# A change to a kernel

A Trainium2 kernel in Tile. Each change is traced through the code before it is run; then its result is given, and at the end why.

## The inputs

From the reference program:

~~~python
D_MODEL = 1024
BATCH = 1
SEQ = 1024
DEPTH = 1
DEC_BATCH = 1
DEC_SEQ = 64
PAST_LEN = 512
CHUNK = 64
EPS = 1e-6
D_PLE = 256
D_FF = 3072
FFN_CONV = 3
D_LRU = 512
LRU_HEADS = 8
LRU_HEAD_DIM = D_LRU // LRU_HEADS
LRU_CONV = 4
LRU_C = 8.0
GLA_HEADS = 4
GLA_DK = 64
GLA_DV = 128
GLA_KEY = GLA_HEADS * GLA_DK
GLA_VAL = GLA_HEADS * GLA_DV
GLA_RANK = 16
GLA_TAU = 16.0
SSD_HEADS = 8
SSD_HEAD_DIM = 64
SSD_INNER = SSD_HEADS * SSD_HEAD_DIM
SSD_GROUPS = 2
SSD_STATE = 128
SSD_CONV = 4
SSD_XBC = SSD_INNER + 2 * SSD_GROUPS * SSD_STATE
D_MIX = D_LRU + GLA_VAL + SSD_INNER
IN_WIDTHS = (D_LRU, D_LRU, GLA_KEY, GLA_KEY, GLA_VAL, GLA_VAL, GLA_RANK, SSD_INNER, SSD_XBC, SSD_HEADS)
D_IN = D_LRU * 2 + GLA_KEY * 2 + GLA_VAL * 2 + GLA_RANK + SSD_INNER + SSD_XBC + SSD_HEADS
kernel_name = "hybrid_streaming_encoder_step"
_first_inputs = setup_inputs
_narrow_inputs = setup_inputs
~~~

The reference program's inputs, by name, type and shape:

~~~text
x_prompt: float32 [1, 1024, 1024]
x_sample: float32 [1, 64, 1024]
state_lru_conv: float32 [1, 1, 3, 512]
state_lru_h: float32 [1, 1, 512]
state_gla: float32 [1, 1, 4, 64, 128]
state_ssd_conv: float32 [1, 1, 3, 1024]
state_ssd: float32 [1, 1, 8, 64, 128]
state_ffn_conv: float32 [1, 1, 2, 3072]
p_prompt: float32 [1, 1, 1024, 256]
p_sample: float32 [1, 1, 64, 256]
norm_mix: float32 [1, 1024]
w_in: float32 [1, 1024, 4120]
lru_conv_w: float32 [1, 4, 512]
lru_conv_b: float32 [1, 512]
lru_w_r: float32 [1, 8, 64, 64]
lru_b_r: float32 [1, 512]
lru_w_i: float32 [1, 8, 64, 64]
lru_b_i: float32 [1, 512]
lru_lambda: float32 [1, 512]
gla_w_lr: float32 [1, 16, 256]
gla_b_lr: float32 [1, 256]
gla_norm: float32 [1, 512]
ssd_conv_w: float32 [1, 4, 1024]
ssd_conv_b: float32 [1, 1024]
ssd_dt_bias: float32 [1, 8]
ssd_a_log: float32 [1, 8]
ssd_d: float32 [1, 8]
ssd_norm: float32 [1, 512]
w_out: float32 [1, 1536, 1024]
norm_ffn: float32 [1, 1024]
ffn_w_gate: float32 [1, 1024, 3072]
ffn_w_up: float32 [1, 1024, 3072]
ffn_conv_w: float32 [1, 3, 3072]
ffn_conv_b: float32 [1, 3072]
ffn_w_down: float32 [1, 3072, 1024]
norm_ple: float32 [1, 1024]
ple_w_gate: float32 [1, 1024, 1024]
ple_w_proj: float32 [1, 256, 1024]
norm_final: float32 [1024]
~~~

## The kernel

This version passes the check below. Parts that the changes do not touch are left out, as marked.

~~~python
import itertools
from contextlib import ExitStack
import concourse.bass as bass
import concourse.tile as tile
from concourse import mybir
from concourse.masks import make_identity
from concourse._compat import with_exitstack
F32 = mybir.dt.float32
F32R = mybir.dt.float32r
I32 = mybir.dt.int32
AF = mybir.ActivationFunctionType
OP = mybir.AluOpType
AX = mybir.AxisListType
PSUM = bass.MemoryType.PSUM
DRAM = bass.MemoryType.DRAM
D = 1024
KD = 8
EPS = 1e-6
CH = [(0, 384), (384, 384), (768, 320)]
NC = len(CH)
TOK = 1088
SEGS = [[(0, 384)], [(0, 384)], [(0, 256), (256, 64)]]
BLK = [(b // 3, (b % 3) * 128, 128) for b in range(8)] + [(2, 256, 64)]
FF = 3072
GF = 4
HF = 544
HI = 272
NP = 9
GP = 3
def f32(ap):
    return ap.bitcast(F32)
@with_exitstack
def trunk(ctx: ExitStack, tc: tile.TileContext, I, O):
    nc = tc.nc
    V, A, G, PE, SY = nc.vector, nc.scalar, nc.gpsimd, nc.tensor, nc.sync
    const = ctx.enter_context(tc.tile_pool(name="const", bufs=1))
    wpool = ctx.enter_context(tc.tile_pool(name="wpool", bufs=3))
    qst, xst, pst = ExitStack(), ExitStack(), ExitStack()
    xnq = qst.enter_context(tc.tile_pool(name="xnq", bufs=1))
    xnp = xst.enter_context(tc.tile_pool(name="xnp", bufs=1))
    mmp = pst.enter_context(tc.tile_pool(name="mmp", bufs=3, space=PSUM))
    smp = pst.enter_context(tc.tile_pool(name="smp", bufs=4, space=PSUM))
    smps = [smp]
    post = ExitStack()
    pop = post.enter_context(tc.tile_pool(name="pop", bufs=1, space=PSUM))
    mmps = [mmp]
    dram = ctx.enter_context(tc.tile_pool(name="dram", bufs=1, space=DRAM))
    mmn = itertools.count()
    def mm_tile():
        pool = mmps[next(mmn) % len(mmps)]
        return pool.tile([128, 512], F32, tag="mm", name="mm")
    def sm_tile():
        return smps[0].tile([128, 512], F32, tag="sm", name="sm")
    A.preload_act_table_set("sqrt_and_others")
    ident = const.tile([128, 128], F32, name="ident")
    make_identity(nc, ident)
    ones = const.tile([128, 128], F32, name="ones")
    G.memset(ones, 1.0)
    cmst = ExitStack()
    cm = cmst.enter_context(tc.tile_pool(name="cm", bufs=1, side="right"))
    tri = cm.tile([128, 128], F32, name="tri")
    G.affine_select(out=tri, in_=ones, pattern=[[1, 128]], compare_op=OP.is_ge, fill=0.0, base=0,
                    channel_multiplier=-1)
    cmask = cm.tile([128, 2, 64], I32, name="cmask")
# ... lines 65 to 67 left out
    eps = const.tile([128, 1], F32, name="eps")
    G.memset(eps, EPS)
    one = const.tile([128, 1], F32, name="one")
    G.memset(one, 1.0)
    par = {}
    def load_pack(i, pack, pool=const):
        n = sum(m for _, m in pack)
        rows = pool.tile([128, 128], F32, tag="rows", name="rows", bufs=1)
        cols = const.tile([128, n], F32, name=f"cols{i}")
# ... lines 77 to 83 left out
        ps = sm_tile()
        PE.transpose(ps[:, :n], rows[:n, :], ident[:n, :n])
        V.tensor_copy(cols, ps[:, :n])
    def start(gen):
        next(gen)
        return gen
    def end(gen):
        for _ in gen:
            pass
    wslots = {"pools": [wpool], "n": 0}
    def unit_load(ap):
        kt, cols = ap.shape[0] // 128, ap.shape[1]
        raw = wpool.tile([128, kt, cols], F32, tag="wr", name="wr", bufs=2)
        SY.dma_start(raw, ap.rearrange("(k p) n -> p k n", p=128))
        return raw
    def unit_split(raw):
        pool = wslots["pools"][wslots["n"] % len(wslots["pools"])]
        wslots["n"] += 1
        hi = pool.tile(list(raw.shape), F32R, tag="wh", name="wh")
        lo = pool.tile(list(raw.shape), F32R, tag="wl", name="wl")
        split(hi, lo, raw)
        return hi, lo
    def unit(ap):
        return unit_split(unit_load(ap))
    lanes = []
    def lane(gen):
        lanes.append([gen, 0])
        return gen
    def tick():
        for e in list(lanes):
            if e[1] > 0:
                e[1] -= 1
            else:
                try:
                    e[1] = next(e[0]) - 1
                except StopIteration:
                    lanes.remove(e)
    def finish(*gens):
        while any(not gens or e[0] in gens for e in lanes):
            tick()
    def mm3(out, terms):
        n = 3 * len(terms)
        every = 8 if n % 8 == 0 else 6
        k = 0
        for wh, wl, xh, xl in terms:
            for w, x in ((wh, xh), (wh, xl), (wl, xh)):
                PE.matmul(out, w, x, start=(k == 0), stop=(k == n - 1))
                k += 1
                if k % every == 0:
                    tick()
    def act_tiles(c):
        w = CH[c][1]
        h = xnp.tile([128, 4, w], F32R, tag=f"h{c}", name=f"h{c}")
        l = xnp.tile([128, 4, w], F32R, tag=f"l{c}", name=f"l{c}")
        return h, l
    def act_rows():
        hl = [xnq.tile([128, 4, TOK], F32R, tag=n, name=n) for n in ("qh", "ql")]
        return [tuple(t[:, :, t0:t0 + w] for t in hl) for t0, w in CH]
    def split(h, l, x):
        A.activation(h, x, AF.Copy)
        V.tensor_sub(l, x, f32(h))
    def feat_terms(u, xs, m, nk, k0=0):
        hi, lo = u
        r = []
        for k in range(nk):
            h, l = xs[(k0 + k) // 4]
            r.append((hi[:, k, m * 128:(m + 1) * 128], lo[:, k, m * 128:(m + 1) * 128],
                      h[:, (k0 + k) % 4, :], l[:, (k0 + k) % 4, :]))
        return r
    def sumsq(pool, c, tot, k, x, scratch=None):
        w = CH[c][1]
        if k == 0:
            if pool is not None:
                tot = pool.tile([128, w], F32, tag=f"nr_t{c}", name="nr_t")
            A.activation(tot, x, AF.Square)
        else:
            sq = sm_tile()[:, :w] if scratch is None else scratch
            A.activation(sq, x, AF.Square)
            V.tensor_add(tot, tot, sq)
        return tot
    def rstd(c, tot, dim):
        w = CH[c][1]
        ps = sm_tile()
        PE.matmul(ps[:, :w], ones, tot, start=True, stop=True)
        A.activation(tot, ps[:, :w], AF.Sqrt, bias=eps, scale=1.0 / dim)
        V.reciprocal(tot, tot)
        return tot
    xsp = [dram.tile([128, KD, w], F32, name=f"xsp{c}") for c, (t0, w) in enumerate(CH)]
    def tokens(name, b):
        lead = "a b t d -> (a b t) d" if name == "p" else "b t d -> (b t) d"
        if b < 8:
            return I[name + "_prompt"].rearrange(lead)[b * 128:(b + 1) * 128, :]
        return I[name + "_sample"].rearrange(lead)
    xn = [list(p) for p in zip([act_tiles(c) for c in range(NC)], act_rows())]
    ypool, p0st = ExitStack(), ExitStack()
    yq = ypool.enter_context(tc.tile_pool(name="yq", bufs=1))
    p0 = p0st.enter_context(tc.tile_pool(name="ph0", bufs=2))
    end(load_pack(0, [("norm_mix", 8)], p0))
    xts = {}
    def xload(b):
        L = BLK[b][2]
        xts[b] = p0.tile([128, D], F32, tag="xt", name="xt", bufs=4)
        SY.dma_start(xts[b][:L, :], tokens("x", b))
    def xblock(b):
        c, off, L = BLK[b]
        sl = slice(off, off + L)
        xt = xts.pop(b)
        x = p0.tile([128, KD, 128], F32, tag="x", name="x", bufs=3)
        sq = x.rearrange("p k t -> p (k t)")
        ss = p0.tile([128, 1], F32, tag="ss", name="ss")
        if b in (0, 2):
            V.scalar_tensor_tensor(sq[:L], xt[:L], 1.0, xt[:L], op0=OP.mult, op1=OP.mult, accum_out=ss[:L])
        else:
            A.activation(sq[:L], xt[:L], AF.Square, accum_out=ss[:L])
        A.activation(ss[:L], ss[:L], AF.Sqrt, bias=eps[:L], scale=1.0 / D)
        V.reciprocal(ss[:L], ss[:L])
        yield 1
# ... lines 201 to 203 left out
        for q in range(2):
            ps = mm_tile() if c == 0 and q else sm_tile()
            for k in range(4):
                PE.transpose(ps[:, k * 128:k * 128 + L], xt[:L, (4 * q + k) * 128:(4 * q + k + 1) * 128],
# ... lines 208 to 210 left out
        rb = p0.tile([128, 128], F32, tag="rb", name="rb")
        A.activation(rb[:, :L], pr[:, :L], AF.Copy)
        for q, ps in enumerate(pss):
            t = p0.tile([128, 4, 128], F32, tag="xg", name="xg", bufs=4)
# ... lines 215 to 220 left out
        for q, ps in enumerate(pss):
            A.activation(x[:, 4 * q:4 * q + 4, :L], ps.rearrange("p (k t) -> p k t", k=4)[:, :, :L], AF.Copy)
        A.dma_start(xsp[c][:, :, sl], x[:, :, :L])
    def xchunk(c):
        bs = [b for b in range(9) if BLK[b][0] == c]
        for b in bs:
            yield from xblock(b)
            if b + 3 in range(6, 9):
                xload(b + 3)
            yield 1
    W = I["w_in"][0]
# ... lines 232 to 235 left out
    outp = yq.tile([128, 80], F32, name="outp")
    qk = [yq.tile([128, 4, w], F32, name=f"qk{c}") for c, (t0, w) in enumerate(CH)]
    lr = yq.tile([80, 384], F32, name="lr")
    dtm = yq.tile([128, 9, 8], F32, name="dtm")
    G.memset(dtm, 0.0)
    swst = ExitStack()
    sw = swst.enter_context(tc.tile_pool(name="sw", bufs=1))
    smw = sw.tile([128, KD, 40], F32, name="smw")
    smh = sw.tile([128, KD, 104], F32R, name="smh")
# ... lines 245 to 252 left out
    def proj(u, c):
        ps = mm_tile()
        mm3(ps[:, :CH[c][1]], feat_terms(u, xn[c], 0, KD))
        return ps
    def qk_in(i, u=None):
        if u is None:
            u = unit(W[:, 1024 + 128 * i:1152 + 128 * i])
        for c in range(NC):
            A.activation(qk[c][:, i, :], proj(u, c)[:, :CH[c][1]], AF.Copy)
            yield c
    def lrdt_in():
        for c, (t0, w) in enumerate(CH):
# ... lines 265 to 271 left out
            dr = sw.tile([40, w], F32, tag="dr", name="dr", bufs=2)
            A.activation(dr, ps[:40, :w], AF.Copy)
            V.tensor_add(lr[32 * c:32 * c + 16, :w], dr[:16, :], ps[64:80, :w])
            V.tensor_add(dr[32:40, :], dr[32:40, :], ps[96:104, :w])
            lane(dt_turn(c, dr))
            yield c
    def dt_turn(c, dr):
        yield 3
        for b in range(9):
            bc, off, L = BLK[b]
            if bc == c:
                ps = sm_tile()
                PE.transpose(ps[:L, :8], dr[32:40, off:off + L], ident[32:40, 32:40])
                V.tensor_copy(dtm[:L, b, :], ps[:L, :8])
    def xchunks():
        for c in (1, 2):
            xl = lane(xchunk(c))
            yield c
            finish(xl)
        yield NC
    def run(*units):
        for _ in zip(*units):
            pass
# ... lines 295 to 300 left out
    def softplus(x, u, z, s):
        A.activation(u, x, AF.Abs)
        A.activation(u, u, AF.Exp, scale=-1.0)
        V.tensor_scalar(z, u, 2.0, None, op0=OP.add)
        V.reciprocal(z, z)
# ... lines 306 to 312 left out
        V.tensor_scalar(x, x, 0.0, None, op0=OP.max)
        V.scalar_tensor_tensor(x, s, 2.0, x, op0=OP.mult, op1=OP.add)
    scw = const.tile([128, 32], F32, name="scw")
    scb = const.tile([128, 8], F32, name="scb")
    gnh, brh, bih, c4, c4m, *spl = [const.tile([128, 4], F32, name=n) for n in (
        "gnh", "brh", "bih", "c4", "c4m", "spl_u", "spl_z", "spl_s")]
    def parameters():
        yield 12
        end(pack1)
        for t, nm in ((scw, "ssd_conv_w"), (scb, "ssd_conv_b"), (gnh, "gla_norm"), (brh, "lru_b_r"), (bih, "lru_b_i")):
            V.tensor_scalar(t, par[nm], 0.5, None, op0=OP.mult)
        yield 1
        V.tensor_scalar(c4, par["lru_lambda"], -1.0, None, op0=OP.mult)
        softplus(c4, *spl)
        V.tensor_scalar(c4, c4, 2.0, None, op0=OP.mult)
        V.tensor_scalar(c4m, c4, -2.0, None, op0=OP.mult)
# ... lines 329 to 334 left out
    mx = mixst.enter_context(tc.tile_pool(name="mx", bufs=1, side="right", reuse_waits="tile"))
    ysp = [dram.tile([128, 4, w], F32, name=f"ysp{c}") for c, (t0, w) in enumerate(CH)]
    lst = ExitStack()
    lp = lst.enter_context(tc.tile_pool(name="lp", bufs=1, side="right", reuse_waits="tile"))
    hsp = [dram.tile([128, 4, w], F32, name=f"hsp{c}") for c, (t0, w) in enumerate(CH)]
    bd = {}
    for nm in ("lru_w_r", "lru_w_i"):
        t = lp.tile([128, 4, 128], F32, name=nm + "_bd")
# ... lines 343 to 347 left out
    def padded(pool, tag, c, width, ps, prev, state, bufs):
        w = CH[c][1]
        pd = width - 1
        raw = pool.tile([128, w + 2 * pd], F32, tag=tag, name=tag, bufs=bufs)
        if c == 0:
            G.memset(raw[:, 0:pd], 0.0)
        else:
            G.tensor_copy(raw[:, 0:pd], prev)
        starts = []
        o = 0
        for i, (s, n) in enumerate(SEGS[c]):
            if i:
                G.tensor_copy(raw[:, o:o + pd], state)
            A.activation(raw[:, o + pd:o + pd + n], ps[:, s:s + n], AF.Copy)
            starts.append(o)
            o += pd + n
        return raw, starts
    def conv(out, raw, starts, c, width, wcol, bias):
        for (s, n), o in zip(SEGS[c], starts):
            A.activation(out[:, s:s + n], raw[:, o:o + n], AF.Identity, bias=bias, scale=wcol(0))
            for j in range(1, width):
                V.scalar_tensor_tensor(out[:, s:s + n], raw[:, o + j:o + j + n], wcol(j), out[:, s:s + n],
                                       op0=OP.mult, op1=OP.add)
    def tails(raw, starts, c, pd, dst_p, dst_s):
        if c == NC - 1:
            for (s, n), o, dst in zip(SEGS[c], starts, (dst_p, dst_s)):
                G.tensor_copy(dst, raw[:, o + n:o + n + pd])
    hprev = {}
    def lru(t):
        u = unit(W[:, 128 * t:128 * t + 128])
        prev = None
        for c, (t0, w) in enumerate(CH):
            ps = proj(u, c)
            raw, st = padded(lp, "lraw", c, 4, ps, prev, par["state_lru_conv"][:, t::4], 2)
            prev = raw[:, 384:387] if c < 2 else None
            tails(raw, st, c, 3, outp[:, t:t + 9:4], outp[:, 12 + t:12 + t + 9:4])
            xc = lp.tile([128, w], F32, tag="l_xc", name="l_xc", bufs=3)
# ... lines 385 to 388 left out
    def lru_rest(t, c, xc):
# ... lines 390 to 396 left out
        s = lp.tile([128, w], F32, tag="l_s", name="l_s", bufs=2)
        ig = lp.tile([128, w], F32, tag="l_i", name="l_i", bufs=2)
        rc = lp.tile([128, w], F32, tag="l_r", name="l_r", bufs=2)
        a = lp.tile([128, w], F32, tag="l_a", name="l_a", bufs=2)
        A.activation(s, pr[:, :w], AF.Tanh, bias=brh[:, t:t + 1], scale=0.5)
        A.activation(ig, pi[:, :w], AF.Tanh, bias=bih[:, t:t + 1], scale=0.5)
        A.activation(rc, s, AF.Exp, bias=c4m[:, t:t + 1], scale=c4m[:, t:t + 1])
        A.activation(s, s, AF.Tanh, bias=c4[:, t:t + 1], scale=c4[:, t:t + 1])
        yield 2
        V.scalar_tensor_tensor(ig, ig, 1.0, xc, op0=OP.add, op1=OP.mult)
        V.scalar_tensor_tensor(a, rc, 1.0, s, op0=OP.add, op1=OP.mult)
        V.tensor_scalar(a, a, -1.0, 1.0, op0=OP.mult, op1=OP.add)
        A.activation(s, s, AF.Sqrt)
        yield 1
        V.scalar_tensor_tensor(rc, rc, 1.0, s, op0=OP.add, op1=OP.mult)
        V.scalar_tensor_tensor(ig, ig, 0.5, rc, op0=OP.mult, op1=OP.mult)
        hh = lp.tile([128, w], F32, tag="l_h", name="l_h", bufs=3)
        for i, (o, n) in enumerate(SEGS[c]):
            init = par["state_lru_h"][:, t:t + 1] if i else (0.0 if c == 0 else hprev[t])
            V.tensor_tensor_scan(hh[:, o:o + n], a[:, o:o + n], ig[:, o:o + n], init, op0=OP.mult, op1=OP.add)
        hprev[t] = hh[:, 383:384] if c < 2 else None
        if c == NC - 1:
            G.tensor_copy(outp[:, 24 + t:25 + t], hh[:, 255:256])
            G.tensor_copy(outp[:, 28 + t:29 + t], hh[:, 319:320])
        SY.dma_start(hsp[c][:, t, :], hh)
    def ssd_tiles(tag):
        return [mx.tile([128, 2, w], F32, tag=f"{tag}{c}", name=f"{tag}{c}") for c, (t0, w) in enumerate(CH)]
    def ssd_in(ti, dst, m):
        u = unit(W[:, 3088 + 128 * ti:3216 + 128 * ti])
        prev = None
        for c, (t0, w) in enumerate(CH):
            ps = proj(u, c)
            raw, st = padded(mx, "raw", c, 4, ps, prev, par["state_ssd_conv"][:, ti::8], 2)
            if c < NC - 1:
                prev = mx.tile([128, 3], F32, tag="halo", name="halo", bufs=4)
# ... lines 432 to 435 left out
            th = mx.tile([128, w], F32, tag="th", name="th")
# ... lines 437 to 439 left out
    def ssd_group(g, xs, bc):
        S = None
        hs = slice(4 * g, 4 * g + 4)
        def decays(b):
            cb = ms.tile([128, 4, 128], F32, tag="s_cb", name="s_cb", bufs=2)
            SY.dma_start(cb, bass.AP(tensor=cumd.tensor, offset=cumd.offset + (b * 8 + 4 * g) * 128,
                                     ap=[[0, 128], [128, 4], [1, 128]]))
            return cb
        nextcb = decays(0)
        yield 3
        for b, (c, off, L) in enumerate(BLK):
            sl = slice(off, off + L)
            X = xs[c]
            cb = nextcb
            if b == 8:
# ... lines 455 to 457 left out
                S = ms.tile([128, 4, 64], F32, tag="s_S", name="s_S", bufs=2)
# ... lines 459 to 465 left out
            dc = ms.tile([128, 4, 128], F32, tag="s_dc", name="s_dc")
# ... lines 467 to 470 left out
            xd = ms.tile([128, 4, 64], F32, tag="s_xd", name="s_xd")
            V.tensor_mul(xd[:L], ps[:L, :256].rearrange("p (h e) -> p h e", h=4),
                         dtm[:L, b, hs, None].to_broadcast([L, 4, 64]))
            bt = ms.tile([128, 128], F32, tag="s_bt", name="s_bt")
            if S is not None:
                A.activation(cb[:, :, :L], cb[:, :, :L], AF.Exp)
            A.activation(bt[:L], ps[:L, 256:384], AF.Copy)
            A.activation(dc[:L, :, :L], dc[:L, :, :L], AF.Exp)
            xw = ms.tile([128, 4, 64], F32, tag="s_xw", name="s_xw")
# ... lines 480 to 495 left out
            if b == 7:
                s0 = ms.tile([128, 2, 128], F32, tag="s_s0", name="s_s0")
# ... lines 498 to 500 left out
            Sn = ms.tile([128, 4, 64], F32, tag="s_S", name="s_S", bufs=2)
            if S is None:
                V.tensor_copy(Sn, pd3)
            else:
                V.tensor_mul(Sn, S, elast[:, b, hs, None].to_broadcast([128, 4, 64]))
                V.tensor_add(Sn, Sn, pd3)
            S = Sn
# ... lines 508 to 513 left out
            if b >= 7:
# ... lines 515 to 518 left out
                so = ms.tile([128, 2, 128], F32, tag="s_xw", name="s_so")
                A.activation(so.rearrange("p t s -> p (t s)"), ps[:, :256], AF.Copy)
                dst = O["p_ssd" if b == 7 else "s_ssd"][0, 0, 4 * g:4 * g + 4].rearrange(
                    "(t h) p s -> (h p) t s", t=2)
                SY.dma_start(dst, so)
    wlr = cm.tile([80, 256], F32, name="wlr")
    for c in range(NC):
        SY.dma_start(wlr[32 * c:32 * c + 16, :], I["gla_w_lr"][0])
    pack2 = start(load_pack(2, [("norm_ffn", 8), ("norm_ple", 8), ("ffn_conv_b", 24), ("state_ffn_conv", 48)]))
# ... lines 528 to 536 left out
    sd = sdst.enter_context(tc.tile_pool(name="sd", bufs=1, reuse_waits="tile"))
    dcol = const.tile([128, 4], F32, name="dcol")
# ... lines 539 to 542 left out
    dtb = sd.tile([128, 8], F32, name="dtb")
    nea = sd.tile([128, 8], F32, name="nea")
# ... lines 545 to 550 left out
    softplus(dtm, *[sd.tile([128, 9, 8], F32, name=f"spd{i}") for i in range(3)])
    dA = mx.tile([128, 9, 8], F32, name="dA")
    V.tensor_mul(dA, dtm, rb(nea))
    G.memset(dA[64:128, 8, :], 0.0)
    cum = mx.tile([128, 9, 8], F32, name="cum")
    wend = mx.tile([128, 9, 8], F32, name="wend")
    elast = mx.tile([128, 9, 8], F32, name="elast")
    ps = sm_tile()
    PE.matmul(ps[:, :72], tri, dA.rearrange("p b h -> p (b h)"), start=True, stop=True)
    V.tensor_copy(cum.rearrange("p b h -> p (b h)"), ps[:, :72])
    ps = sm_tile()
# ... lines 562 to 565 left out
    ps = sm_tile()
    PE.transpose(ps[:72, :128], cum.rearrange("p b h -> p (b h)"), ident)
    cumT = sd.tile([72, 128], F32, name="cumT")
    V.tensor_copy(cumT, ps[:72, :128])
    cumd = dram.tile([72, 128], F32, name="cumd")
# ... lines 571 to 580 left out
    yp = ypool.enter_context(tc.tile_pool(name="yp", bufs=1, reuse_waits="tile"))
    msst = ExitStack()
    ms = msst.enter_context(tc.tile_pool(name="ms", bufs=1, reuse_waits="tile"))
# ... lines 584 to 586 left out
    vp = vst.enter_context(tc.tile_pool(name="vp", bufs=1, reuse_waits="tile"))
    vb = [vp.tile([128, 512], F32, name=f"vb{b}") for b in range(9)]
    def values():
        for hf in range(2):
            us = [unit(W[512 * q:512 * q + 512, 1536 + 256 * hf:1792 + 256 * hf]) for q in range(2)]
            for b, (c, off, L) in enumerate(BLK):
                ps = mm_tile()
                terms = []
                for k in range(KD):
                    h, l = xn[c][k // 4]
                    u = us[k // 4]
                    terms.append((h[:, k % 4, off:off + L], l[:, k % 4, off:off + L], u[0][:, k % 4, :],
                                  u[1][:, k % 4, :]))
                mm3(ps[:L, :256], terms)
                A.activation(vb[b][:L, 256 * hf:256 * hf + 256], ps[:L, :256], AF.Copy)
    gst = ExitStack()
    gp = gst.enter_context(tc.tile_pool(name="gp", bufs=1, side="right", reuse_waits="tile"))
    NS = 2
    Sg = []
    for i in range(NS):
        t = gp.tile([128, 2, 2, 128], F32, name=f"Sg{i}")
# ... lines 608 to 610 left out
    for i in range(2):
        t = gp.tile([128, 4, 128], F32, name=f"gsT{i}")
        G.memset(t, 0.0)
        sT.append(t)
    dec = [gp.tile([128, 2, 6], F32, name=f"dec{c}") for c in range(NC)]
    ki = {}
    def gla_gate(c):
        t0, w = CH[c]
        n = w // 64
        ki[c] = gp.tile([128, 2, w], F32, tag="ki", name=f"ki{c}", bufs=2)
        for t in range(2):
            ps = sm_tile()
            r = slice(32 * c, 32 * c + 16)
            PE.matmul(ps[:, :w], wlr[r, t * 128:(t + 1) * 128], lr[r, :w], start=True, stop=True)
            yield 1
            b = par["gla_b_lr"][:, t:t + 1]
            e = gp.tile([128, w], F32, tag="g_e", name="g_e")
            a = gp.tile([128, w], F32, tag="g_a", name="g_a")
            cu = gp.tile([128, w], F32, tag="g_c", name="g_c")
            tc.keep_in_program_order(A.preload_act_table_set("natural_log_exp_and_others"))
            A.activation(e, ps[:, :w], AF.Abs, bias=b)
            V.tensor_scalar(a, ps[:, :w], b, 0.0, op0=OP.add, op1=OP.min)
            A.activation(e, e, AF.Exp, scale=-1.0)
            A.activation(e, e, AF.Ln, bias=one)
            yield 1
            V.tensor_sub(a, a, e)
# ... lines 637 to 641 left out
            yield 1
            A.activation(e, cu, AF.Exp, scale=1.0 / 16)
            V.scalar_tensor_tensor(qk[c][:, t, :], qk[c][:, t, :], 0.125, e, op0=OP.mult, op1=OP.mult)
            G.tensor_copy(dec[c][:, t, :n], e3[:, :, 63])
            V.tensor_sub(a3, c3[:, :, 63:64].to_broadcast([128, n, 64]), c3)
            A.activation(a, a, AF.Exp, scale=1.0 / 16)
            A.activation(cu, cu, AF.Exp, scale=-1.0 / 16)
            yield 1
            V.tensor_mul(ki[c][:, t, :], qk[c][:, 2 + t, :], cu)
            V.tensor_mul(qk[c][:, 2 + t, :], qk[c][:, 2 + t, :], a)
    gstate = {"i": 0, "first": True}
    def gla_block(b):
        c, off, L = BLK[b]
        ncc = L // 64
        if b == 8:
# ... lines 657 to 662 left out
        Q, KK, v = qk[c], ki[c], vb[b]
        sl = slice(off, off + L)
        ps = sm_tile()
        for t in range(2):
# ... lines 667 to 670 left out
        for s in range(2):
            ps = sm_tile()
            pss.append(ps)
            for t in range(2):
                for cc in range(ncc):
                    o = off + 64 * cc
                    PE.matmul(ps[64 * cc:64 * cc + 64, t * 64:t * 64 + 64], KK[64 * s:64 * s + 64, t, o:o + 64],
                              Q[64 * s:64 * s + 64, t, o:o + 64], start=True, stop=True)
        yield 1
        ke = gp.tile([128, 256], F32, tag="g_ke", name="g_ke", bufs=2)
        A.activation(ke[:L, :], pk[:L, :256], AF.Copy)
        for s, ps in enumerate(pss):
            for cc in range(ncc):
                r = slice(64 * cc, 64 * cc + 64)
                V.copy_predicated(st[r, s::2, r], cmask[r], ps[r, :128].rearrange("p (t i) -> p t i", t=2))
        yield 1
        po = pop.tile([128, 512], F32, tag="po", name="po")
# ... lines 688 to 690 left out
        for cc in range(ncc):
            S = Sg[gstate["i"]]
            r = slice(64 * cc, 64 * cc + 64)
            if not gstate["first"]:
                for t in range(2):
                    PE.matmul(po[r, t * 256:(t + 1) * 256], Q[:, t, off + 64 * cc:off + 64 * cc + 64],
                              S[:, t].rearrange("p s e -> p (s e)"), start=False, stop=True,
                              skip_group_check=True)
# ... lines 699 to 706 left out
            Sn = Sg[i]
            g = (off + 64 * cc) // 64
            for s in range(2):
                q = slice(64 * s, 64 * s + 64)
                if gstate["first"]:
                    V.tensor_copy(Sn[q, :, s, :], pd[q, :256].rearrange("p (t e) -> p t e", t=2))
                else:
                    for t in range(2):
                        V.scalar_tensor_tensor(Sn[q, t, s, :], S[q, t, s, :], dec[c][q, t, g:g + 1],
# ... lines 716 to 719 left out
        if b >= 7:
            dst = O["p_gla" if b == 7 else "s_gla"][0, 0]
            S = Sg[gstate["i"]]
            for s in range(2):
                SY.dma_start(dst[s::2].rearrange("h k e -> k h e"), S[64 * s:64 * s + 64, :, s, :])
        outs.append(lane(gla_out(Q, sl, L, po)))
    def gla_out(Q, sl, L, po):
        on = gp.tile([128, 4, 128], F32, tag="g_on", name="g_on", bufs=2)
        p3 = po.rearrange("p (h e) -> p h e", h=4)
        A.activation(on[:L], p3[:L], AF.Square)
        ss = gp.tile([128, 4], F32, tag="g_ss", name="g_ss", bufs=2)
        V.reduce_sum(ss[:L], on[:L], axis=AX.X)
        yield 1
        A.activation(ss[:L], ss[:L], AF.Sqrt, bias=eps[:L], scale=1.0 / 128)
        V.reciprocal(ss[:L], ss[:L])
        V.tensor_mul(on[:L], p3[:L], ss[:L, :, None].to_broadcast([L, 4, 128]))
# ... lines 736 to 739 left out
        yield 1
        A.activation(Q[:, :, sl], pt.rearrange("p (h e) -> p h e", h=4)[:, :, :L], AF.Copy)
    gated, done, outs = [], [], []
    def gla_gates():
        for c in range(NC):
            while c == 2 and 0 not in done:
                yield 1
            yield from gla_gate(c)
            yield 1
            gated.append(c)
    def gla():
        for c in range(NC):
            while not vready or c not in gated:
                yield 1
            for b in range(9):
                if BLK[b][0] == c:
                    yield from gla_block(b)
            done.append(c)
    def gate(col, apply, after=None):
        for t in range(4):
            u = unit(W[:, col + 128 * t:col + 128 * t + 128])
            for c in range(NC):
                apply(proj(u, c), c, t)
                if after is not None:
                    after(c, t)
    def gate_b(ps, c, t):
        w = CH[c][1]
        th = yp.tile([128, w], F32, tag="gth", name="gth", bufs=2)
        A.activation(th, ps[:, :w], AF.Tanh, scale=0.5)
        V.scalar_tensor_tensor(th, th, 1.0, ps[:, :w], op0=OP.add, op1=OP.mult)
        V.scalar_tensor_tensor(qk[c][:, t, :], qk[c][:, t, :], gnh[:, t:t + 1], th, op0=OP.mult, op1=OP.mult)
    yad = [dram.tile([128, 4, w], F32, name=f"yad{c}") for c, (t0, w) in enumerate(CH)]
    def gate_a(ps, c, t):
        w = CH[c][1]
        th = yp.tile([128, w], F32, tag="gth", name="gth", bufs=2)
        y = yp.tile([128, w], F32, tag="gy", name="gy", bufs=2)
        SY.dma_start(y, hsp[c][:, t, :])
        A.activation(th, ps[:, :w], AF.Gelu_apprx_tanh)
        V.tensor_mul(y, y, th)
        SY.dma_start(yad[c][:, t, :], y)
    def gate_c(ps, c, t):
        w = CH[c][1]
        th = yp.tile([128, w], F32, tag="gth", name="gth", bufs=2)
        y = yc[c][:, t, :]
        SY.dma_start(y, ysp[c][:, t, :])
        A.activation(th, ps[:, :w], AF.Tanh, scale=0.5)
        V.scalar_tensor_tensor(th, th, 1.0, ps[:, :w], op0=OP.add, op1=OP.mult)
        V.scalar_tensor_tensor(y, y, 0.5, th, op0=OP.mult, op1=OP.mult)
        xtot[c] = sumsq(nrm, c, xtot[c], t, y,
                        yp.tile([128, w], F32, tag="gy", name="gy", bufs=2) if t else None)
    def flush_outp():
        ps = sm_tile()
        PE.transpose(ps[:80, :128], outp, ident)
        ot = yq.tile([80, 128], F32, name="outpT")
        V.tensor_copy(ot, ps[:80, :128])
        r = 0
        for nm, n in (("p_lru_conv", 12), ("s_lru_conv", 12), ("p_lru_h", 4), ("s_lru_h", 4),
                      ("p_ssd_conv", 24), ("s_ssd_conv", 24)):
            dst = O[nm]
            SY.dma_start(bass.AP(tensor=dst.tensor, offset=dst.offset, ap=[[128, n], [1, 128]]), ot[r:r + n, :])
            r += n
# ... lines 801 to 819 left out
    mmps[:] = [mmp, mmp, mmp, pst.enter_context(tc.tile_pool(name="mmx", bufs=1, space=PSUM))]
# ... lines 821 to 827 left out
    xp = xst2.enter_context(tc.tile_pool(name="xp", bufs=1, side="right", reuse_waits="tile"))
    nrm = xst2.enter_context(tc.tile_pool(name="nrm", bufs=1, side="right", reuse_waits="tile"))
    ost = ExitStack()
    op = ost.enter_context(tc.tile_pool(name="op", bufs=1, side="right", reuse_waits="tile"))
    xtot = [None] * NC
    yc = [op.tile([128, 4, w], F32, name=f"yc{c}") for c, (t0, w) in enumerate(CH)]
    XK = [xp.tile([128, 4, TOK], F32, name=f"X{i}") for i in range(2)]
    xspill = dram.tile([128, KD, TOK], F32, name="xspill")
    hidd = dram.tile([128, FF // 128 - 2 * NP, TOK], F32, name="hidd")
    hq = {n: dram.tile([128, NP, HF], F32, name="hq_" + n) for n in ("b11", "t2", "t1", "b21", "t3", "b22", "t4")}
    ppd = dram.tile([128, KD, TOK], F32, name="ppd")
    WO = I["w_out"][0]
    bq = act_rows()
    ys = {"a": [], "b": bq, "c": []}
    def xv(c, m):
        t0, w = CH[c]
        return XK[m // 4][:, m % 4, t0:t0 + w]
    def to_parts(key, c, x):
        if key == "b":
            h, l = bq[c]
        else:
            h, l = act_tiles(c)
            ys[key].append((h, l))
        split(h, l, x)
    def between(c, t):
        t0, w = CH[c]
        if t == 1:
            for i in range(2):
                SY.dma_start(XK[i][:, :, t0:t0 + w], xsp[c][:, 4 * i:4 * i + 4, :])
        if t == 3:
            y = op.tile([128, 4, CH[c][1]], F32, tag="ya", name="ya")
            SY.dma_start(y, yad[c])
            to_parts("a", c, y)
            to_parts("b", c, qk[c])
    gate(2576, gate_c, between)
    def norm_c():
        for c in range(NC):
            tot = rstd(c, xtot[c], 512)
            yield 2
            for k in range(4):
                V.scalar_tensor_tensor(yc[c][:, k, :], yc[c][:, k, :], par["ssd_norm"][:, k:k + 1], tot,
                                       op0=OP.mult, op1=OP.mult)
                yield 1
    def acc(c, m, ps, last):
        w = CH[c][1]
        V.tensor_add(xv(c, m), xv(c, m), ps[:, :w])
        if last:
            xtot[c] = sumsq(nrm, c, xtot[c], m, xv(c, m))
            last(c, m)
    def add_proj(rows, ins, k, after=None, last=None):
        cols = 1024 // k
        nm = cols // 128
        nu = D // cols
        def one(u, c, q):
            for m in range(nm):
                ps = mm_tile()
                mm3(ps[:, :CH[c][1]], feat_terms(u, [ins[c]], m, k))
                acc(c, nm * q + m, ps, last)
        if after:
            us = [unit(rows[:, cols * q:cols * q + cols]) for q in range(nu)]
            for c in range(NC):
                for q in range(nu):
                    one(us[q], c, q)
                after(c)
        else:
            for q in range(nu):
                u = unit(rows[:, cols * q:cols * q + cols])
                for c in range(NC):
                    one(u, c, q)
    nc_lane = lane(norm_c())
    add_proj(WO[0:512], ys["a"], 4)
    finish(nc_lane)
    for c in range(NC):
        to_parts("c", c, yc[c])
    add_proj(WO[512:1024], ys["b"], 4)
# ... lines 903 to 905 left out
    ept = est.enter_context(tc.tile_pool(name="ept", bufs=1, reuse_waits="tile"))
    wx = est.enter_context(tc.tile_pool(name="wx", bufs=3, reuse_waits="tile"))
    pTt = [ept.tile([128, 2, TOK], F32R, name=n) for n in ("pTh", "pTl")]
    def embedding():
        pt8 = ept.tile([128, 8, 256], F32, name="pt8")
        pt1 = ept.tile([64, 256], F32, name="pt1")
# ... lines 912 to 914 left out
        yield 12
        for b, (c, off, L) in enumerate(BLK):
            pt = pt8[:, b, :] if b < 8 else pt1
            t0 = CH[c][0] + off
            ps = sm_tile()
            for k in range(2):
# ... lines 921 to 926 left out
    def norm_rows(c):
# ... lines 928 to 934 left out
        if c == 1:
            h, l = [xnq.tile([128, KD, HF], F32R, tag=n, name=n) for n in ("qh", "ql")]
# ... lines 937 to 940 left out
    def spill(c, m):
        t0, w = CH[c]
        if m % 2:
            SY.dma_start(xspill[:, m - 1:m + 1, t0:t0 + w], XK[m // 4][:, m % 4 - 1:m % 4 + 1, t0:t0 + w])
# ... lines 945 to 950 left out
    for q in range(2):
        u = unit(I["ple_w_proj"][0][:, 512 * q:512 * q + 512])
        for m in range(4):
            for c, (t0, w) in enumerate(CH):
                ps = mm_tile()
                mm3(ps[:, :w], feat_terms(u, [tuple(t[:, :, t0:t0 + w] for t in pTt)], m, 2))
                po = ept.tile([128, w], F32, tag="po", name="po", bufs=4)
                A.activation(po, ps[:, :w], AF.Copy)
                SY.dma_start(ppd[:, 4 * q + m, t0:t0 + w], po)
    finish()
# ... lines 961 to 964 left out
    rp1 = rst.enter_context(tc.tile_pool(name="rp1", bufs=1, reuse_waits="tile"))
    def half(name, pool):
        return tuple(pool.tile([128, 4, HF], F32R, name=name + n) for n in "hl")
    t1, t2 = [half(n, rp1) for n in ("t1", "t2")]
    rp2 = rst.enter_context(tc.tile_pool(name="rp2", bufs=1, reuse_waits="tile"))
    t3, b22, t4 = [half(n, rp2) for n in ("t3", "b22", "t4")]
    w2 = rst.enter_context(tc.tile_pool(name="w2", bufs=1, reuse_waits="tile"))
    WG, WU, WD = I["ffn_w_gate"][0], I["ffn_w_up"][0], I["ffn_w_down"][0]
    wslots["pools"] = [wpool]
    def quad_weights(ap, pool, cut):
# ... lines 975 to 978 left out
        s12 = pool.tile([128, 2 * n, 128], F32, tag="s12", name="s12")
# ... lines 980 to 982 left out
        be = unit_split(s12)
        s34 = pool.tile([128, 2 * n, 128], F32, tag="s34", name="s34")
# ... lines 985 to 988 left out
        de = tuple(pool.tile([128, n, 128], F32R, tag=t, name=t) for t in ("dh", "dl"))
# ... lines 990 to 993 left out
    def halves(t, i):
        return t[:, 4 * i:4 * i + 4, :]
    first = quad_weights(WG[:, 0:256], w2, halves)
    for a, n in ((0, 224), (224, 320)):
        s = slice(a, a + n)
        x11, x12 = XK[0][:, :, a:a + n], XK[0][:, :, HF + a:HF + a + n]
        x21, x22 = XK[1][:, :, a:a + n], XK[1][:, :, HF + a:HF + a + n]
# ... lines 1001 to 1010 left out
    qp = qpst.enter_context(tc.tile_pool(name="qp", bufs=1, space=PSUM, reuse_waits="tile"))
    smps[0] = qpst.enter_context(tc.tile_pool(name="smq", bufs=2, space=PSUM, reuse_waits="tile"))
    def prod(ps, w, x, new):
        for i in range(2):
            n, kt = 0, w[0].shape[1]
            for k in range(kt):
                for wt, xt in ((w[0], x[0]), (w[0], x[1]), (w[1], x[0])):
                    PE.matmul(ps[:, i, :HI], wt[:, k, :], xt[:, k, HI * i:HI * i + HI], start=new and n == 0,
                              stop=n == 3 * kt - 1, skip_group_check=True)
                    n += 1
    def quad_psum():
        t = [qp.tile([128, 2, 512], F32, tag=n, name=n) for n in ("qa", "qb", "qd")]
        return t + [x[:, :, :HI] for x in t]
    def by_halves(*ts):
        return [t.rearrange("p (i n) -> p i n", i=2) for t in ts]
    def quad(w, take11, places):
        A_, B_, D_, pa, pb, pd = quad_psum()
        o11, = by_halves(w2.tile([128, HF], F32, tag="o11", name="o11"))
        prod(A_, w["a11"], xq["b11"], True)
        A.activation(o11, pa, AF.Copy)
        yield
        o12, o21, o22 = by_halves(*places())
# ... lines 1033 to 1044 left out
    def to_g11(ps):
        A.activation(by_halves(raws[0][:, 2:2 + HF])[0], ps, AF.Copy)
    def gate_places():
        return raws[0][:, 2 + HF:], raws[1][:, 2:2 + HF], raws[1][:, 2 + HF:]
    first = start(quad(first, to_g11, gate_places))
    for a, n in ((0, 224), (224, 320)):
        s = slice(a, a + n)
        split(b22[0][:, :, s], b22[1][:, :, s], XK[1][:, :, HF + a:HF + a + n])
        split(t4[0][:, :, s], t4[1][:, :, s], XK[1][:, :, a:a + n])
    xst2.close()
    fop = ctx.enter_context(tc.tile_pool(name="fop", bufs=1, side="right", reuse_waits="tile"))
    frp = ctx.enter_context(tc.tile_pool(name="frp", bufs=2, side="right", reuse_waits="tile"))
    stp = ctx.enter_context(tc.tile_pool(name="stp", bufs=2, side="right", reuse_waits="tile"))
    fp = fst.enter_context(tc.tile_pool(name="fp", bufs=1, side="right", reuse_waits="tile"))
    fouts = fop.tile([128, 96], F32, name="fouts")
    def conv_rows(j, raw):
        wcol = lambda q: par["ffn_conv_w"][:, q * 24 + j:q * 24 + j + 1]
        bias = par["ffn_conv_b"][:, j:j + 1]
        G.tensor_copy(fouts[:, j:j + 25:24], raw[:, 1024:1026])
        G.tensor_copy(fouts[:, 48 + j:48 + j + 25:24], raw[:, TOK:TOK + 2])
        t = fp.tile([128, TOK], F32, tag="ft", name="ft", bufs=2)
        A.activation(t, raw[:, 0:TOK], AF.Identity, bias=bias, scale=wcol(0))
        for q in (1, 2):
            V.scalar_tensor_tensor(t, raw[:, q:q + TOK], wcol(q), t, op0=OP.mult, op1=OP.add)
        sx = fp.tile([128, 4], F32, tag="sx", name="sx", bufs=2)
        G.tensor_copy(sx[:, 0:2], par["state_ffn_conv"][:, j::24])
        G.tensor_copy(sx[:, 2:4], raw[:, 1026:1028])
        e = t[:, 1024:1026]
        V.tensor_scalar(e, sx[:, 0:2], wcol(0), bias, op0=OP.mult, op1=OP.add)
        for q in (1, 2):
            V.scalar_tensor_tensor(e, sx[:, q:q + 2], wcol(q), e, op0=OP.mult, op1=OP.add)
        A.activation(t, t, AF.Gelu_apprx_tanh)
        return t
    Lh, Rh = slice(0, HF), slice(HF, TOK)
    for p in range(FF // 256):
        cols = slice(256 * p, 256 * p + 256)
        raws = []
        for i in range(2):
            r = frp.tile([128, 2 + TOK], F32, tag="fraw", name="fraw")
            G.memset(r[:, 0:2], 0.0)
            raws.append(r)
        end(quad(quad_weights(WG[:, cols], w2, halves), to_g11, gate_places) if p else first)
        ts = [conv_rows(2 * p + i, raws[i]) for i in range(2)]
        u0 = fp.tile([128, HF], F32, tag="u0", name="u0")
        u1 = fp.tile([128, TOK], F32, tag="u1", name="u1")
        def to_u11(ps):
            t = ts[0][:, Lh].rearrange("p (i n) -> p i n", i=2)
            V.tensor_mul(t, t, ps)
# ... lines 1093 to 1107 left out
    ps = sm_tile()
    PE.transpose(ps[:96, :128], fouts, ident)
    fo = fp.tile([96, 128], F32, name="foutsT")
# ... lines 1111 to 1117 left out
    xp = ctx.enter_context(tc.tile_pool(name="xq", bufs=1, side="right", reuse_waits="tile"))
    XM = [xp.tile([128, TOK], F32, name=f"Xm{m}") for m in range(KD)]
    def x_load(q):
        for m in (2 * q, 2 * q + 1):
            SY.dma_start(XM[m], xspill[:, m, :])
    def xv(c, m):
        t0, w = CH[c]
        return XM[m][:, t0:t0 + w]
    dst_ = ExitStack()
    w3 = dst_.enter_context(tc.tile_pool(name="w3", bufs=1, reuse_waits="tile"))
    dp = dst_.enter_context(tc.tile_pool(name="dp", bufs=1, reuse_waits="tile"))
    Z = []
    for i in range(2):
        t = frp.tile([128, 2 + TOK], F32, tag="fraw", name="Z")
        Z += [t[:, Lh], t[:, Rh]]
    def inner(n):
        return tuple(dp.tile([128, GP, HF], F32R, tag=n + i, name=n + i) for i in "hl")
    def down_weights(g, q):
        return quad_weights(WD[256 * GP * g:256 * GP * (g + 1), 256 * q:256 * q + 256], w3, lambda t, i: t[:, i::2, :])
    for g in range(NP // GP):
        w = down_weights(g, 0)
        hs = {n: inner(n) for n in ("t1", "b21", "b11", "t2", "t3", "b22", "t4")}
        for n, src in hq.items():
            st = stp.tile([128, GP, HF], F32, tag="st", name="st")
            SY.dma_start(st, src[:, GP * g:GP * g + GP, :])
            split(hs[n][0], hs[n][1], st)
            if g == 0 and n == "t2":
                x_load(0)
        for q in range(4):
            if q:
                w = down_weights(g, q)
            if g == 0 and q < 3:
                x_load(q + 1)
            A_, B_, D_, pa, pb, pd = quad_psum()
# ... lines 1152 to 1154 left out
            if g:
                V.tensor_add(z, z, pa)
            else:
                A.activation(z, pa, AF.Copy)
            prod(B_, w["s2"], hs["t2"], True)
            V.tensor_add(c12, c12, pb)
# ... lines 1161 to 1175 left out
    xnp = ctx.enter_context(tc.tile_pool(name="xnd", bufs=2, reuse_waits="tile"))
    wx = ctx.enter_context(tc.tile_pool(name="wy", bufs=1, reuse_waits="tile"))
    nrm = ctx.enter_context(tc.tile_pool(name="nrq", bufs=1, side="right", reuse_waits="tile"))
    mmps[:] = [ctx.enter_context(tc.tile_pool(name="mmd", bufs=4, space=PSUM, reuse_waits="tile"))]
    smps[0] = ctx.enter_context(tc.tile_pool(name="smd", bufs=4, space=PSUM, reuse_waits="tile"))
    wslots["pools"], wslots["n"] = [wpool, wpool, wpool, wx], 0
    def act_tiles(c):
        w = CH[c][1]
        return tuple(xnp.tile([128, 4, w], F32R, tag=f"{n}{c}", name=f"d{n}{c}") for n in "hl")
    xn[:] = [[], [], []]
    def x_parts(c, m):
        if m % 4 == 0:
            xn[c].append(act_tiles(c))
        h, l = xn[c][-1]
        split(h[:, m % 4, :], l[:, m % 4, :], xv(c, m))
    def scale(c):
        yield 3
        rstd(c, xtot[c], D)
    normed = [None] * NC
    def before_ple(c):
        normed[c] = lane(scale(c))
    for k0, k in ((2 * NP, 2), (2 * NP + 2, 4)):
        ins = []
        for c, (t0, w) in enumerate(CH):
            st = stp.tile([128, k, w], F32, tag="st", name="st")
            SY.dma_start(st, hidd[:, k0 - 2 * NP:k0 - 2 * NP + k, t0:t0 + w])
            h, l = act_tiles(c)
            split(h[:, :k, :], l[:, :k, :], st)
            ins.append((h, l))
        last = k == 4
        add_proj(WD[k0 * 128:(k0 + k) * 128], ins, k, before_ple if last else None, x_parts if last else None)
    WP = I["ple_w_gate"][0]
    us = {}
    def ple_unit(m):
        wslots["pools"] = [wpool]
        raw = unit_load(WP[:, 128 * m:128 * m + 128])
        V.tensor_mul(raw, raw, par["norm_ple"][:, :, None].to_broadcast([128, KD, 128]))
        us[m] = unit_split(raw)
    ple_unit(0)
    ple_unit(1)
    ep = ctx.enter_context(tc.tile_pool(name="ep", bufs=1, reuse_waits="tile"))
    gfin = ep.tile([128, D], F32, name="gfin")
    src = I["norm_final"]
    SY.dma_start(gfin, bass.AP(tensor=src.tensor, offset=src.offset, ap=[[0, 128], [1, D]]))
    yo, fs = {}, {}
    def to_tokens(b, q):
        c, off, L = BLK[b]
        gain = gfin[:L, 512 * q:512 * q + 512]
        if q == 0:
            fs[b] = ep.tile([128, 2], F32, tag="fs", name="fs", bufs=5)
        y = ep.tile([128, 512], F32, tag="yo", name="yo", bufs=8)
        ps = sm_tile()
        for k in range(4):
            PE.transpose(ps[:L, k * 128:(k + 1) * 128], xv(c, 4 * q + k)[:, off:off + L], ident)
        A.activation(y[:L, :], ps[:L, :], AF.Square, accum_out=fs[b][:L, q:q + 1])
        if q == 0:
            V.tensor_mul(y[:L, :], ps[:L, :], gain)
            yo[b] = y
            return
        r = fs[b][:L, 0:1]
        V.tensor_add(r, r, fs[b][:L, 1:2])
        A.activation(r, r, AF.Sqrt, bias=eps[:L], scale=1.0 / D)
        V.reciprocal(r, r)
        y0 = yo.pop(b)
        A.activation(y0[:L, :], y0[:L, :], AF.Copy, scale=r)
        V.scalar_tensor_tensor(y[:L, :], ps[:L, :], r, gain, op0=OP.mult, op1=OP.mult)
        dst = O["y_prompt"][0, b * 128:(b + 1) * 128, :] if b < 8 else O["y_sample"][0]
        for h, t in enumerate((y0, y)):
            SY.dma_start(dst[:, 512 * h:512 * h + 512], t[:L, :])
    order = [(m, c) for c in range(NC) for m in (0, 1)] + [(m, c) for m in range(2, 6) for c in range(NC)]
    order += [(m, c) for c in range(NC) for m in (6, 7)]
    for n, (m, c) in enumerate(order):
        t0, w = CH[c]
        if m not in us:
            ple_unit(m)
            if m == 6:
                ple_unit(7)
        if m == 0:
            finish(normed[c])
        pp = ep.tile([128, w], F32, tag="pp", name="pp", bufs=3)
        SY.dma_start(pp, ppd[:, m, t0:t0 + w])
        ps = proj(us[m], c)
        sg = ep.tile([128, w], F32, tag="sg", name="sg", bufs=2)
        V.tensor_mul(sg, ps[:, :w], xtot[c])
        A.activation(sg, sg, AF.Sigmoid)
        V.tensor_mul(sg, sg, pp)
        V.tensor_add(xv(c, m), xv(c, m), sg)
        if m == 5 and c == NC - 1:
            for b in range(6, 9):
                to_tokens(b, 0)
        elif m == 7:
            for b in range(9):
                if BLK[b][0] == c:
                    if c < NC - 1:
                        to_tokens(b, 0)
                    to_tokens(b, 1)
_INS = ["x_prompt", "x_sample", "state_lru_conv", "state_lru_h", "state_gla", "state_ssd_conv", "state_ssd",
        "state_ffn_conv", "p_prompt", "p_sample", "norm_mix", "w_in", "lru_conv_w", "lru_conv_b", "lru_w_r", "lru_b_r",
        "lru_w_i", "lru_b_i", "lru_lambda", "gla_w_lr", "gla_b_lr", "gla_norm", "ssd_conv_w", "ssd_conv_b",
        "ssd_dt_bias", "ssd_a_log", "ssd_d", "ssd_norm", "w_out", "norm_ffn", "ffn_w_gate", "ffn_w_up", "ffn_conv_w",
        "ffn_conv_b", "ffn_w_down", "norm_ple", "ple_w_gate", "ple_w_proj", "norm_final"]
_OUTS = [("y_prompt", (1, 1024, 1024)), ("y_sample", (1, 64, 1024)),
         ("p_lru_conv", (1, 1, 3, 512)), ("p_lru_h", (1, 1, 512)), ("p_gla", (1, 1, 4, 64, 128)),
         ("p_ssd_conv", (1, 1, 3, 1024)), ("p_ssd", (1, 1, 8, 64, 128)), ("p_ffn_conv", (1, 1, 2, 3072)),
         ("s_lru_conv", (1, 1, 3, 512)), ("s_lru_h", (1, 1, 512)), ("s_gla", (1, 1, 4, 64, 128)),
         ("s_ssd_conv", (1, 1, 3, 1024)), ("s_ssd", (1, 1, 8, 64, 128)), ("s_ffn_conv", (1, 1, 2, 3072))]
def kernel(**inputs):
    import numpy as _np
    import concourse.bacc as _bacc
    import concourse.tile as _tile
    from concourse import mybir as _mybir
    from concourse.bass_utils import run_bass_kernel_spmd as _run
    nc = _bacc.Bacc("TRN2", target_bir_lowering=False, num_devices=1)
    arrays, ins, outs = {}, {}, {}
    for name in _INS:
        a = _np.ascontiguousarray(inputs[name])
        arrays[f"in_{name}_dram"] = a
        ins[name] = nc.dram_tensor(f"in_{name}_dram", a.shape, _mybir.dt.from_np(a.dtype), kind="ExternalInput").ap()
    for name, shape in _OUTS:
        dt = _mybir.dt.from_np(_np.dtype("float32"))
        outs[name] = nc.dram_tensor(f"out_{name}_dram", shape, dt, kind="ExternalOutput").ap()
    with _tile.TileContext(nc) as tc:
        trunk(tc, ins, outs)
    r = _run(nc, [arrays], core_ids=[0])
    return tuple(r.results[0][f"out_{name}_dram"] for name, _ in _OUTS)
~~~

## The check

Each version is built for the chip and then run in the instruction-level simulator with its race detector on. The run must end, and the outputs must be finite and agree with the reference within bounds. A version can fail by a data race, a semaphore race, a deadlock, NaN or inf, wrong values, a read of memory that it has not written, or a refusal by the build. The simulator fills memory that was never written with NaN and refuses most reads of bytes that still belong to an earlier tile. Tile gives a tile its slot at its first write; tiles of one tag take their slots in the order in which the code first writes them, while other ready work may be reordered; a deadlock over slots is found when the kernel is built.

## Change 1, to the kernel above

~~~diff
--- before.py
+++ after.py
@@ -1218,27 +1218,36 @@
     src = I["norm_final"]
     SY.dma_start(gfin, bass.AP(tensor=src.tensor, offset=src.offset, ap=[[0, 128], [1, D]]))
     yo, fs = {}, {}
+    half2 = {}
     def to_tokens(b, q):
         c, off, L = BLK[b]
-        gain = gfin[:L, 512 * q:512 * q + 512]
-        if q == 0:
-            fs[b] = ep.tile([128, 2], F32, tag="fs", name="fs", bufs=5)
-        y = ep.tile([128, 512], F32, tag="yo", name="yo", bufs=8)
+        n = b % 3
+        if n == 0 and q == 0:
+            fs[c] = ep.tile([128, 2, 3], F32, tag="fs", name="fs", bufs=3)
+            if c == NC - 1:
+                G.memset(fs[c], 0.0)
+        y = ep.tile([128, 512], F32, tag="yo", name="yo", bufs=9)
         ps = sm_tile()
         for k in range(4):
             PE.transpose(ps[:L, k * 128:(k + 1) * 128], xv(c, 4 * q + k)[:, off:off + L], ident)
-        A.activation(y[:L, :], ps[:L, :], AF.Square, accum_out=fs[b][:L, q:q + 1])
+        A.activation(y[:L, :], ps[:L, :], AF.Square, accum_out=fs[c][:L, q, n:n + 1])
         if q == 0:
-            V.tensor_mul(y[:L, :], ps[:L, :], gain)
+            V.tensor_mul(y[:L, :], ps[:L, :], gfin[:L, 0:512])
             yo[b] = y
-            return
-        r = fs[b][:L, 0:1]
-        V.tensor_add(r, r, fs[b][:L, 1:2])
-        A.activation(r, r, AF.Sqrt, bias=eps[:L], scale=1.0 / D)
+        else:
+            half2[b] = y, ps
+    def scales(c, ns):
+        r = fs[c][:, 0, ns]
+        V.tensor_add(r, r, fs[c][:, 1, ns])
+        A.activation(r, r, AF.Sqrt, bias=eps, scale=1.0 / D)
         V.reciprocal(r, r)
+    def put(b):
+        c, off, L = BLK[b]
+        r = fs[c][:L, 0, b % 3:b % 3 + 1]
         y0 = yo.pop(b)
-        A.activation(y0[:L, :], y0[:L, :], AF.Copy, scale=r)
-        V.scalar_tensor_tensor(y[:L, :], ps[:L, :], r, gain, op0=OP.mult, op1=OP.mult)
+        y, ps = half2.pop(b)
+        V.scalar_tensor_tensor(y[:L, :], ps[:L, :], r, gfin[:L, 512:1024], op0=OP.mult, op1=OP.mult)
+        V.tensor_scalar(y0[:L, :], y0[:L, :], r, None, op0=OP.mult)
         dst = O["y_prompt"][0, b * 128:(b + 1) * 128, :] if b < 8 else O["y_sample"][0]
         for h, t in enumerate((y0, y)):
             SY.dma_start(dst[:, 512 * h:512 * h + 512], t[:L, :])
@@ -1257,18 +1266,26 @@
         ps = proj(us[m], c)
         sg = ep.tile([128, w], F32, tag="sg", name="sg", bufs=2)
         V.tensor_mul(sg, ps[:, :w], xtot[c])
-        A.activation(sg, sg, AF.Sigmoid)
+        sig = A.activation(sg, sg, AF.Sigmoid)
         V.tensor_mul(sg, sg, pp)
         V.tensor_add(xv(c, m), xv(c, m), sg)
         if m == 5 and c == NC - 1:
             for b in range(6, 9):
                 to_tokens(b, 0)
+        elif m == 6 and c:
+            with tc.issue_after(sig.ins):
+                scales(c - 1, slice(0, 3))
+            for b in range(3 * c - 3, 3 * c):
+                put(b)
+        elif m == 7 and c < NC - 1:
+            for b in range(3 * c, 3 * c + 3):
+                to_tokens(b, 0)
+                to_tokens(b, 1)
         elif m == 7:
-            for b in range(9):
-                if BLK[b][0] == c:
-                    if c < NC - 1:
-                        to_tokens(b, 0)
-                    to_tokens(b, 1)
+            for b in range(6, 9):
+                to_tokens(b, 1)
+                scales(c, slice(b - 6, b - 5))
+                put(b)
 _INS = ["x_prompt", "x_sample", "state_lru_conv", "state_lru_h", "state_gla", "state_ssd_conv", "state_ssd",
         "state_ffn_conv", "p_prompt", "p_sample", "norm_mix", "w_in", "lru_conv_w", "lru_conv_b", "lru_w_r", "lru_b_r",
         "lru_w_i", "lru_b_i", "lru_lambda", "gla_w_lr", "gla_b_lr", "gla_norm", "ssd_conv_w", "ssd_conv_b",
~~~

### Trace

1. The diff, hunk by hunk.
   - `half2 = {}` is a new Python map that holds a `(y, ps)` pair per block.
   - `to_tokens`: tag `fs` goes from [128,2] with 5 slots, one tile per block, to [128,2,3] with 3 slots, one per chunk. `G.memset` is applied for chunk 2. Tag `yo` goes from 8 to 9 slots. The q=1 half now parks its tile `y` and its PSUM bank `ps`.
   - `scales(c, ns)` is new: add, Sqrt and reciprocal over columns `ns` on all 128 partitions.
   - `put(b)` is new: it scales both halves and issues both stores. The scaling of y0 moves from ScalarE to VectorE.
   - Main loop: `sig` is captured, a branch `m == 6 and c` is added, and `m == 7` is split in two.

2. Order of calls. `order` ends with (6,0),(7,0),(6,1),(7,1),(6,2),(7,2), after (5,2) closes the middle part.
   - (5,2): `to_tokens(6..8, 0)`.
   - (6,0): `m == 6 and c` is false, and no other branch is taken.
   - (7,0): blocks 0,1,2, both halves.
   - (6,1): `scales(0, 0:3)`, `put(0..2)`.
   - (7,1): blocks 3,4,5, both halves.
   - (6,2): `scales(1, 0:3)`, `put(3..5)`.
   - (7,2): for b=6,7,8: second half, `scales(2, b-6:b-5)`, `put(b)`.

   Every block gets q=0, then q=1, then one put. `yo.pop(b)` and `half2.pop(b)` always find their key.

3. Indices. `BLK` puts b at chunk `b // 3` for b<8 and block 8 at chunk 2, so `n = b % 3` is 0,1,2 in each chunk. `fs[c]` is created at n=0, q=0: b=6 for chunk 2 at (5,2), b=0 at (7,0), b=3 at (7,1). Three tiles meet three slots, so none is ever reused. `put` reads column `b % 3` of row 0, where `scales` left the reciprocal.

4. Is any byte of `fs` read unwritten? For chunks 0 and 1, L is 128 for all blocks. The Square accumulators write [:128, q, n] for both q and all three n before `scales(c, 0:3)`. For chunk 2, block 8 writes only 64 partitions while `scales` reads 128. `G.memset(fs[c], 0.0)` runs first in program order and Tile tracks the overlap with the accumulator writes. Rows 64–127 give sqrt(0 + 1e-6) and a reciprocal of 1000, which is finite. `put(8)` reads only `[:64]`. The single-column calls touch b-6 = 0,1,2, each after that block's q=1.

5. Arithmetic. Row 0 plus row 1 is the sum over all 1024 features, scaled by 1/D with eps added, as before. y0 holds `ps * gfin[0:512]` and is multiplied by r. y becomes `ps * r * gfin[512:1024]`. The Square that first fills y in q=1 is scratch, and `scalar_tensor_tensor` overwrites all `[:L]`. In q=0 `tensor_mul` overwrites it. The values match the old formula.

6. PSUM: can the parked banks starve the transposes? `smd` has 4 slots and `mmd` has 4, which fills the 8 banks. At (7,0) the six sm tiles in order are b0q0, b0q1 (parked), b1q0, b1q1 (parked), b2q0, b2q1 (parked). Each q0 tile frees after its Square and `tensor_mul`. If slots rotated strictly, b2q1 as the sixth tile would need b0q1's slot, whose release waits on `scales(0)`, which waits on b2q1: a cycle. Tile takes a slot from the free pool at first write, however, so b2q1 takes one of the two slots left by q0 tiles. At most 3 are parked and one always turns over.

7. Does something else need sm slots between (7,0) and the puts at (6,1)? `proj` uses `mm_tile`. `tick` could run `scale(c)`, which calls `rstd` and `sm_tile`, but `finish(normed[c])` at m=0 has drained those lanes. At (7,1) the parked tiles of chunk 0 are released by puts already traced. At (7,2) each block parks one bank and puts it at once.

8. Early transposes. b3q0 needs only features 0–3 of chunk 1, ready well before (6,1), so the scheduler may hoist it. It takes the fourth sm slot, after b2q1 in tag order. Its Square then needs a `yo` slot. The puts it would wait for need `sig` at (6,1), proj(6,1) in `mmd`, and VectorE work, none of which needs sm or `yo`. No cycle forms.

9. `yo` count. (5,2) takes 3, held to the end. (7,0) takes 6: 9 in total, exactly the slots. The first `yo` write of (7,1) waits for stores from `put(0..2)`, traced before it. (7,1) again reaches 3 + 6 = 9. (7,2) takes 3 more from those freed by `put(3..5)`. Eight slots would have fallen short; nine suffice.

10. `issue_after(sig.ins)`. It adds a NoSync edge to the one ScalarE instruction in `scales`, the Sqrt. Sigmoid of (6,c) does not depend on chunk c-1's sums, so the edge points forward only. VectorE's add and reciprocal keep their data dependencies, and semaphores for Sqrt to reciprocal and reciprocal to `put` are Tile's. The pointer scalar r read by VectorE right after a VectorE reciprocal is the stale-read case named in the Trainium skill's "VectorE: DVE Perf Modes"; it needs a semaphore, and Tile tracks that read-after-write itself.

11. Operand legality. `accum_out=fs[c][:L, q, n:n+1]` is [L,1]. `fs[c][:, 0, ns]` is [128,3] or [128,1]. `scalar_tensor_tensor` takes one PSUM tensor, an SBUF gain and an SBUF pointer, so the one-PSUM-input limit in "PSUM — Partial Sum Buffer" holds. All operands start at partition 0. The GpSimd memset is in SBUF.

12. Space. `ep`: 4096 + 9·2048 + 3·1536 + 2·1536 + about 96 = 30304. With wpool 32768, fop 384, frp 8768, stp 13056, xq 34816, xnd 69632, wy 8192 and nrq 4352 the sum is 202272 bytes. The visible `const` tiles add roughly 4 KiB, against about 208 KiB. `load_pack` is partly left out, so its columns are estimated; about 6 KiB remains after a growth of 2 KiB.

13. Weighing. Indices, sums, initialisation and slot counts close. The riskiest access is the parked `ps` held from (7,c) to (6,c+1): three of four sm slots stay busy, and it is closed by `bufs=4` on `smd` with free-pool allocation and by the absence of other `sm_tile` calls in between. The tight `yo` count is closed by `bufs=9`. The forecast is a pass, with residual risk in slot allocation.

Verdict before the run: it passes the check (chance of passing: 86 in 100).

### Result

The version passed the check. It also gave the right result on a Trainium2 chip.

## Why change 1 passed

A near version deadlocked:

~~~text
DeadlockException: Deadlock detected!
Tile yo_16674 (needed by I-16680, InstActivation from kernel.py::1233) is waiting for a slot of tag 'yo' (without tag= or offset=, a tile's tag is its name) of pool 'ep' (bufs=8); all of that tag's slots are held by yo_16533, yo_16541, yo_16549, yo_16636, yo_16644, yo_16651, yo_16659, yo_16666.
Tile sm_16770 (needed by I-16771, InstMatmult from kernel.py::1232) is waiting for a slot of tag 'sm' (without tag= or offset=, a tile's tag is its name) of pool 'smd' (bufs=4); all of that tag's slots are held by sm_16645, sm_16660, sm_16675, sm_16762.
[cut]
~~~

From that version to this one:

~~~diff
--- before.py
+++ after.py
@@ -1224,8 +1224,8 @@
         n = b % 3
         if n == 0 and q == 0:
-            fs[c] = ep.tile([128, 2, 3], F32, tag="fs", name="fs", bufs=2)
+            fs[c] = ep.tile([128, 2, 3], F32, tag="fs", name="fs", bufs=3)
             if c == NC - 1:
                 G.memset(fs[c], 0.0)
-        y = ep.tile([128, 512], F32, tag="yo", name="yo", bufs=8)
+        y = ep.tile([128, 512], F32, tag="yo", name="yo", bufs=9)
         ps = sm_tile()
         for k in range(4):
~~~

The easiest place to break is tag `yo`. At (5,2), `to_tokens(b, 0)` for blocks 6, 7 and 8 takes three tiles, which are held until `put` at (7,2). At (7,0), blocks 0, 1 and 2 take two each. Nothing frees one before `scales(0, ...)`, which needs all six Squares. That makes 3 + 6 = 9, the printed `bufs=9`. (7,1) reaches 9 again after `put(0..2)`.

The near version has `bufs=8`. Its message lists eight holders. By count these are the three early tiles and the first five of (7,0), so `yo_16674` is likely block 2's second half. Its Square cannot start, so `scales` cannot run and no `put` frees a tile. Of the sm slots, three likely belong to parked second halves (`sm_16675` is the blocked one) and `sm_16762` to block 3's first half. The `sm_16770` wait follows from the same stall.

The `fs` change from 2 to 3 slots also differs. The shown part of the message names no `fs` wait, and that change alone is not run. The rule comes from the code's counts and the message: tiles whose release needs a later tile of the same tag must fit in its slots together with that later tile.

The trace in hindsight. Step 9 decided it: it counted 3 + 6 = 9 and said "Eight slots would have fallen short", which the near version's message bears out. Steps 6 to 8 rightly found three parked sm tiles plus one that turns over. Step 12 is false in "visible `const` tiles add roughly 4 KiB": the printed ones, with `rows`, `cols0` and `cols2`, come to 2432 bytes, and `cols1` can add at most 512. The space sum also rests on left-out lines. Step 13 ranks the parked `ps` first, while the near version broke first on `yo`, a tightness the step names second. The pass settles the doubts over slot allocation and space; the chip run gave the right result.

To carry over. When a change defers the release of tiles until a batch is complete, add the tiles held from earlier calls to the full batch and compare the sum with `bufs` for each tag, in SBUF and PSUM separately.
